# A change to a kernel

A Trainium2 kernel in raw Bass. Each change is traced through the code before it is run; then its result is given, and at the end why.

## The inputs

From the reference program:

~~~python
D_MODEL = 1024
BATCH = 1
SEQ = 256
DEPTH = 1
POOL_WIDTH = D_MODEL // 2
POOL_WINDOWS = (2, 4, 8, 16)
N_POOL_GROUPS = 4
POOL_GROUP = POOL_WIDTH // N_POOL_GROUPS
HEAD_DIM = 64
N_Q_HEADS = (D_MODEL // 2) // HEAD_DIM
N_KV_HEADS = N_Q_HEADS // 4
Q_PER_KV = N_Q_HEADS // N_KV_HEADS
ATTN_WIDTH = N_Q_HEADS * HEAD_DIM
KV_WIDTH = N_KV_HEADS * HEAD_DIM
WINDOW = 128
BLOCK = 128
N_BUCKETS = 32
MAX_DISTANCE = 128
N_EXPERTS = 32
TOP_K = 4
D_FF = D_MODEL
SWIGLU_LIMIT = 7.0
SWIGLU_ALPHA = 1.702
RMS_EPS = 1e-5
IN_WIDTH = POOL_WIDTH + ATTN_WIDTH + 2 * KV_WIDTH + 2 * D_MODEL
SPLITS = (POOL_WIDTH,
          POOL_WIDTH + ATTN_WIDTH,
          POOL_WIDTH + ATTN_WIDTH + KV_WIDTH,
          POOL_WIDTH + ATTN_WIDTH + 2 * KV_WIDTH,
          POOL_WIDTH + ATTN_WIDTH + 2 * KV_WIDTH + D_MODEL)
kernel_name = "hybrid_pool_swa_sink_moe"
_drawn_inputs = setup_inputs
def setup_inputs(seed: int = 0) -> dict:
    key = jax.random.key(seed)
    ks = jax.random.split(key, 20)
    f32 = jnp.float32
    n = lambda k, shape, s: jax.random.normal(k, shape, f32) * s
    return {
        "x": n(ks[0], (BATCH, SEQ, D_MODEL), 1.0),
        "norm1_g": 1.0 + n(ks[1], (DEPTH, D_MODEL), 0.02),
        "w_in": n(ks[2], (DEPTH, D_MODEL, IN_WIDTH), D_MODEL ** -0.5),
        "pool_w": n(ks[3], (DEPTH, N_POOL_GROUPS, POOL_GROUP, POOL_GROUP), POOL_GROUP ** -0.5),
        "pool_scale": 1.0 + n(ks[4], (DEPTH, POOL_WIDTH), 0.02),
        "w_pool_proj": n(ks[5], (DEPTH, POOL_WIDTH, D_MODEL), POOL_WIDTH ** -0.5),
        "sinks": n(ks[6], (DEPTH, N_Q_HEADS), 1.0),
        "w_attn_proj": n(ks[7], (DEPTH, ATTN_WIDTH, D_MODEL), ATTN_WIDTH ** -0.5),
        "w_out": n(ks[8], (DEPTH, D_MODEL, D_MODEL), D_MODEL ** -0.5),
        "norm2_g": 1.0 + n(ks[9], (DEPTH, D_MODEL), 0.02),
        "w_router": n(ks[10], (DEPTH, D_MODEL, N_EXPERTS), D_MODEL ** -0.5),
        "b_router": n(ks[11], (DEPTH, N_EXPERTS), 0.01),
        "w_up": n(ks[12], (DEPTH, N_EXPERTS, D_MODEL, 2 * D_FF), D_MODEL ** -0.5),
        "b_up": n(ks[13], (DEPTH, N_EXPERTS, 2 * D_FF), 0.01),
        "w_down": n(ks[14], (DEPTH, N_EXPERTS, D_FF, D_MODEL), D_FF ** -0.5),
        "b_down": n(ks[15], (DEPTH, N_EXPERTS, D_MODEL), 0.01),
        "rel_bias": n(ks[16], (N_BUCKETS, N_Q_HEADS), 0.5),
        "final_g": 1.0 + n(ks[17], (D_MODEL,), 0.02),
    }
def setup_inputs(seed=0):
    import zlib
    import numpy as np
    out = dict(_drawn_inputs(seed))
    spreads = {}
    factors = {'sinks': 2.829, 'b_up': 8.0, 'b_down': 8.0, 'final_g': 2.871}
    for name, (base, spread) in spreads.items():
        noise = np.random.default_rng([zlib.crc32(name.encode()), seed]).standard_normal(out[name].shape)
        drawn = base * np.exp(spread * noise) if base else spread * noise
        out[name] = __import__('jax').numpy.asarray(drawn.astype(out[name].dtype))
    for name, factor in factors.items():
        out[name] = (out[name] * factor).astype(out[name].dtype)
    return out
~~~

## The kernel

This version passes the check below. Parts that the changes do not touch are left out, as marked.

~~~python
import math
from contextlib import ExitStack
import numpy as np
import concourse.bass as bass
from concourse import mybir
F32 = mybir.dt.float32
I32 = mybir.dt.int32
ALU = mybir.AluOpType
ACT = mybir.ActivationFunctionType
AX = mybir.AxisListType
P = 128
D = 1024
SEQ = 256
TT = SEQ // P
KD = D // P
# ... lines 16 to 19 left out
HEADS, KV_HEADS, HD = 8, 2, 64
ATTN_WIDTH = HEADS * HD
KW = ATTN_WIDTH // P
WINDOW = 128
N_BUCKETS, MAX_DISTANCE = 32, 128
MASKED = -1e30
E, TOP_K = 32, 4
# ... lines 27 to 31 left out
NJ, CH = 4, 512
CF = CH // 2
UNRANKED = 1024.0
R = 10
SLOT = KD * CH
LANDED = 16
C_U, C_KV, C_Q, C_GP, W_POOL, C_GPA, W_ATTN, C_GA, C_GA2, W_OUT0, W_OUT1 = range(11)
# ... lines 39 to 41 left out
GATE_ATTN_AT = GATE_POOL_AT + D
KK, MH = 4, 2
# ... lines 44 to 51 stand in the diff
         + [(f"gate_pool{c}", "dve") for c in range(KD - 1)]
# ... lines 53 to 60 stand in the diff
    d = np.maximum(dist, 1).astype(np.float32)
# ... lines 62 to 72 left out
def hybrid_block_kernel(nc, x, norm1_g, w_in, pool_w, pool_scale, w_pool_proj, sinks, w_attn_proj,
# ... lines 74 to 77 left out
    w_in_d, w_up_d, w_down_d = w_in[0], w_up[0], w_down[0]
    skew = nc.dram_tensor("skew", [HEADS, 3 * WINDOW], F32, kind="Internal").ap()
    with ExitStack() as ctx:
        def sb(name, shape, dt=F32):
            return ctx.enter_context(nc.sbuf_tensor(name, shape, dt))
        def sem(name):
            return ctx.enter_context(nc.semaphore(name))
        ring = sb("ring", [P, R, SLOT])
        bank = [ctx.enter_context(nc.psum_tensor(f"bank{i}", [P, CH], F32)) for i in range(8)]
# ... lines 87 to 98 stand in the diff
        pick = u_buf[:, 0:2 * P].rearrange("p (t s) -> p t s", t=TT)
        spread = u_buf[:, 2 * P:4 * P].rearrange("p (t s) -> p t s", t=TT)
        spreadT = u_buf[:, 4 * P:6 * P]
        extra = u_buf[:, 6 * P:6 * P + 320]
        logits = u_buf[:, D:D + TT * E].rearrange("p (t e) -> p t e", t=TT)
        z_buf = sb("z_buf", [P, D])
# ... lines 105 to 117 stand in the diff
        pwt = pw_buf[:, :].rearrange("p (g d) -> p g d", g=NG)
        bup = pw_buf[:, 0:CH]
        row_buf = sb("row_buf", [P, 2 * P])
        ones, before = row_buf[:, 0:P], row_buf[:, P:2 * P]
        rows = row_buf[:, 0:P].rearrange("p (e s) -> p e s", e=2)
        ident_e = sb("ident_e", [P, E])
        g2x = sb("g2x", [P, KD])
        ident = sb("ident", [P, P])
# ... lines 126 to 128 left out
        rt_buf = sb("rt_buf", [P, KD * E])
        w_rt = rt_buf[:, :].rearrange("p (k e) -> p k e", k=KD)
# ... lines 131 to 138 stand in the diff
        inv_cnt = sb("inv_cnt", [P, NG, PAD])
# ... lines 140 to 143 left out
        served = sb("served", [P, E])
        top = sb("top", [P, TT, 8])
        more = small[:, 36:36 + TT]
# ... lines 147 to 149 left out
        fourths = small[:, 52:52 + TT * TOP_K].rearrange("p (t k) -> p t k", t=TT)
# ... lines 151 to 154 left out
        bias_row = y[0:HEADS, 0:3 * WINDOW]
# ... lines 156 to 164 stand in the diff
        result = x1r
        fin_slot = ALL_LOADS % R
# ... lines 167 to 173 stand in the diff
        skew_written, band_loaded, stored = sem("skew_written"), sem("band_loaded"), sem("stored")
        consts = sem("consts")
        unit_done = sem("unit_done")
# ... lines 177 to 183 stand in the diff
        sig_ready, mixed_ready = sem("sig_ready"), sem("mixed_ready")
        centred, expd_ready = sem("centred"), sem("expd_ready")
        chosen_ready, gates_ready = sem("chosen_ready"), sem("gates_ready")
        extra_ready = sem("extra_ready")
# ... lines 188 to 199 left out
        pick_ready, spread_ready, rows_ready = sem("pick_ready"), sem("spread_ready"), sem("rows_ready")
        gather_done, xg_copied = sem("gather_done"), sem("xg_copied")
        spreadT_done, spreadT_copied = sem("spreadT_done"), sem("spreadT_copied")
        scatter_done = sem("scatter_done")
# ... lines 204 to 209 stand in the diff
        def load_at(n):
# ... lines 211 to 216 stand in the diff
        @block.sync
        def _(sp):
# ... lines 219 to 225 stand in the diff
            def load_expert(slot, load, pair, split=False):
                dst = ring[:, slot, :]
# ... lines 228 to 235 left out
                else:
# ... lines 237 to 240 left out
                    for i, ks in enumerate(parts):
                        for e in range(2):
# ... lines 243 to 251 stand in the diff
            load_w_in(C_GPA, W_IN_LOAD.index(C_GPA))
            load_rows(W_ATTN, w_attn_proj[0])
            sp.wait_ge(unit_done, UNIT["pool1"] + 1)
            for j in range(NJ):
                sp.dma_start(bup[j * E:(j + 1) * E, :], b_up[0][:, j * CH:(j + 1) * CH]).then_inc(bup_loaded, 16)
            sp.wait_ge(unit_done, UNIT["attn1"] + 1)
            load_w_in(C_GA, W_IN_LOAD.index(C_GA))
            load_w_in(C_GA2, W_IN_LOAD.index(C_GA2))
# ... lines 260 to 266 stand in the diff
                    back, g = back + LOADS, g - 1
                kk, m = back // 2, (back - UP_LOADS) // 2
                if back >= UP_LOADS:
                    sp.wait_ge(down_done, MH * g + m + 1)
                elif kk == KK - 1:
                    sp.wait_ge(cols_done, NJ * (g + 1))
                else:
                    sp.wait_ge(up_done, (KK - 1) * g + kk + 1)
            for g in range(PASSES):
# ... lines 276 to 281 stand in the diff
            sp.wait_ge(extra_ready, 1)
            extras = sp.value_load(n_extra[0:1, 0:1], min_val=0, max_val=LISTED)
# ... lines 284 to 303 left out
        def _(pool):
# ... lines 305 to 325 left out
            for step in range(NG):
# ... lines 327 to 331 left out
                nc.gpsimd.tensor_tensor(dst[:, step:NG, PAD:], src[:, step:NG, PAD:],
                                        src[:, step:NG, PAD - far:PAD + SEQ - far], ALU.add).then_inc(summed, 1)
                src = dst
        @block.scalar
# ... lines 336 to 341 stand in the diff
                ins.then_inc(act_step, 1)
                act.wait_ge(act_step, steps[0])
            act.wait_ge(consts, 3)
# ... lines 345 to 363 stand in the diff
                    ins = nc.scalar.activation(pooledT[:, g, :], bank[UNIT[f"pool{i}"] % 8][:, (g % 2) * SEQ:(g % 2 + 1) * SEQ],
                                               ACT.Copy, scale=psc[:, g:g + 1])
                ins.then_inc(emptied["act"], 1)
# ... lines 367 to 382 left out
            for i in range(1, 6, 2):
                u = UNIT[f"probsT{i}"]
                act.wait_ge(unit_done, u + 1)
                dst = probsT1[:, 2 * i:2 * i + 2] if i < 4 else probsT0[:, 4 * (i - 4):4 * (i - 4) + 4]
                dst = dst.rearrange("p h k q -> p (h k q)") if i < 4 else dst.rearrange("p h q -> p (h q)")
# ... lines 388 to 404 stand in the diff
            nc.scalar.activation(expd, dist_max, ACT.Exp).then_inc(expd_ready, 1)
# ... lines 406 to 433 left out
            link(nc.scalar.activation(warm, eps, ACT.Sqrt))
# ... lines 435 to 441 stand in the diff
                                                  scale=1.0 / D))
                    else:
                        nc.scalar.activation(std[:, t:t + 1], ss_half[:, t, 1:2], ACT.Sqrt, bias=late_bias[:, t:t + 1],
                                             scale=1.0 / D).then_inc(std_ready, 1)
        @block.tensor
        def _(pe):
            def begin(name):
                n = UNIT[name]
# ... lines 450 to 471 stand in the diff
                for k in range(kn):
# ... lines 473 to 483 stand in the diff
            project(b[:, 0:SEQ], chunk(C_KV), 0, hT, KD)
# ... lines 485 to 539 left out
            for i in range(2):
# ... lines 541 to 544 left out
                for hp in (2 * i, 2 * i + 1):
                    at = (hp % 2) * SEQ
                    for blk, kt in ((0, 0), (1, 0), (1, 1)):
                        for h in (2 * hp, 2 * hp + 1):
                            lo = HD * (h % 2)
                            rhs = probsT1[:, h, kt, :] if blk else probsT0[:, h, :]
                            ins = nc.tensor.matmul(b[lo:lo + HD, at + blk * P:at + (blk + 1) * P],
                                                   vv[:, kt, HD * (h // 4):HD * (h // 4 + 1)], rhs,
# ... lines 553 to 602 stand in the diff
            nc.tensor.matmul(b[:, 0:E], ones, chosen[:, 1, :], start=False, stop=True).then_inc(unit_done, 1)
            def gather(g, half, b):
                pe.wait_ge(pick_ready, g + 1)
                for k in range(4):
                    for t in range(TT):
                        ins = nc.tensor.matmul(b[:, k * P:(k + 1) * P], x1r[:, t, (4 * half + k) * P:(4 * half + k + 1) * P],
                                               pick[:, t, :], start=(t == 0), stop=(t == TT - 1))
                ins.then_inc(gather_done, 1)
# ... lines 611 to 620 left out
            def down_bias(t):
                for j in range(NJ):
# ... lines 623 to 632 stand in the diff
                if m >= 1:
# ... lines 634 to 637 left out
            def pe_pass(g, slot_load, following, split, first):
                def up(k, j, w):
# ... lines 640 to 646 stand in the diff
                    if kk % 2 == 0:
# ... lines 648 to 653 stand in the diff
                            pe.wait_ge(bdn_loaded, 16 * NJ)
# ... lines 655 to 662 left out
                        turn_spread(g)
# ... lines 664 to 669 stand in the diff
                        for j in range(NJ):
# ... lines 671 to 713 left out
                for q in range(4):
                    t, n = q % 2, q // 2
                    if t == 0:
# ... lines 717 to 728 stand in the diff
                    return ring[:, slot_of(g * LOADS + load), :]
# ... lines 730 to 751 left out
        def _(dve):
            steps = [0]
            def link(ins):
                steps[0] += 1
                ins.then_inc(dve_step, 1)
                dve.wait_ge(dve_step, steps[0])
            def unit(name):
                dve.wait_ge(unit_done, UNIT[name] + 1)
                return bank[UNIT[name] % 8]
            def empties(ins):
                ins.then_inc(emptied["dve"], 1)
# ... lines 763 to 772 stand in the diff
            for g, w in enumerate(POOL_WINDOWS):
                ins = nc.vector.tensor_scalar(inv_cnt[:, g, :], ids0[:, 0:PAD], 1.0, float(w), ALU.add, ALU.min)
            link(ins)
# ... lines 776 to 790 stand in the diff
                empties(nc.vector.tensor_copy(uT[:, 2 * i:2 * i + 2, PAD:], b[:, :].rearrange("p (g t) -> p g t", g=2)))
# ... lines 792 to 847 left out
            for i in range(2):
                b = unit(f"attn{i}")
                empties(nc.vector.tensor_copy(attnT[:, 2 * i:2 * i + 2, :].rearrange("p k (b q) -> p (k b) q", q=P),
# ... lines 851 to 893 stand in the diff
            dve.wait_ge(*emptied_at("ranks"))
# ... lines 895 to 908 left out
            def copy_xg(g, n, b):
                dve.wait_ge(gather_done, g * 2 + (n + 1))
                nc.vector.tensor_tensor(xgT[:, 4 * n:4 * n + 4, :], b[:, :].rearrange("p (k s) -> p k s", k=4),
                                        g2x[:, 4 * n:4 * n + 4].unsqueeze(2).broadcast_to([P, 4, P]), ALU.mult).then_inc(xg_copied, 1)
# ... lines 913 to 928 left out
            def dve_pass(g, following):
# ... lines 930 to 945 left out
                nc.vector.tensor_copy(y[:, CH:2 * CH], down_banks[1][:, :]).then_inc(y1_copied, 1)
                for q in range(4):
# ... lines 948 to 955 stand in the diff
            link(nc.vector.reciprocal(ginv, gsum))
            nc.vector.tensor_tensor(gate[:, :, :], expd, ginv.unsqueeze(2).broadcast_to([P, TT, E]), ALU.mult).then_inc(gates_ready, 1)
# ... lines 958 to 965 stand in the diff
            fuller, best, live = extra[:, 144:160], extra[:, 160:176], extra[:, 176:192]
# ... lines 967 to 987 left out
            for g in range(PASSES):
# ... lines 989 to 994 stand in the diff
# ... lines 995 to 1031 left out
~~~

## The check

Each version is built for the chip and then run in the instruction-level simulator with its race detector on. The run must end, and the outputs must be finite and agree with the reference within bounds. A version can fail by a data race, a semaphore race, a deadlock, NaN or inf, wrong values, a read of memory that it has not written, or a refusal by the build. The simulator fills memory that was never written with NaN and refuses most reads of bytes that still belong to an earlier tile.

## Change 1, to the kernel above

~~~diff
--- before.py
+++ after.py
@@ -44,8 +44,8 @@
 UP_LOADS = 2 * KK
 LOADS = UP_LOADS + 2 * MH
 ALL_LOADS = MIXER_LOADS + PASSES * LOADS
-UNITS = ([("vectors", "dve"), ("bias_rows", "dve")]
-         + [(f"xT{m}", "dve") for m in range(4)]
+UNITS = ([(f"xT{m}", "act") for m in range(4)]
+         + [("rstd_rows", "hT"), ("bias_rows", "dve")]
          + [("u0", "dve"), ("u1", "dve"), ("kv", "dve"), ("q0", "act"), ("q1", "act")]
          + [("pool0", "act"), ("pool1", "act")]
          + [(f"scores1_{i}", "dve") for i in range(4)] + [(f"scores0_{i}", "dve") for i in range(2)]
@@ -53,8 +53,9 @@
          + [(f"probsT{i}", "act" if i % 2 else "dve") for i in range(6)]
          + [(f"gate_pool{KD - 1}", "dve"), ("attn0", "dve"), ("attn1", "dve")]
          + [(f"gate_attn{c}", "dve") for c in range(KD)]
-         + [("out0", "dve"), ("out1", "dve"), ("out2", "dve"), ("x1T0", "dve"), ("x1T1", "dve"), ("logits0", "dve")]
-         + [("x1T2", "dve"), ("out3", "dve"), ("x1T3", "dve"), ("logits1", "dve"), ("ranks", "dve"), ("served", "dve")])
+         + [(f"outT{i}", "x1T") for i in range(4)] + [("logits", "dve")]
+         + [("back0", "act"), ("back1", "act"), ("back2", "x1"), ("back3", "x1")]
+         + [("ranks", "dve"), ("served", "dve")])
 UNIT = {name: n for n, (name, _) in enumerate(UNITS)}
 def t5_bucket(dist):
     max_exact = N_BUCKETS // 2
@@ -87,12 +88,14 @@
         acc = sb("acc", [P, TT, D])
         h_buf = sb("h_buf", [P, 2 * D])
         hT = h_buf[:, :].rearrange("p (k t) -> p k t", k=KD)
-        x1r = h_buf[:, :].rearrange("p (t d) -> p t d", t=TT)
+        x1T = hT
+        hid = h_buf[:, 0:D]
+        hidT = h_buf[:, D:2 * D].rearrange("p (k s) -> p k s", k=KD)
+        squares = h_buf[:, :].rearrange("p (t d) -> p t d", t=TT)
         m_buf = sb("m_buf", [P, 2 * D])
-        xr = m_buf[:, :].rearrange("p (t d) -> p t d", t=TT)
+        diag = m_buf[:, 0:2 * P].rearrange("p (t s) -> p t s", t=TT)
         mixedT = m_buf[:, :].rearrange("p (k t) -> p k t", k=KD)
-        hid = m_buf[:, 0:D]
-        hidT = m_buf[:, D:2 * D].rearrange("p (k s) -> p k s", k=KD)
+        x1r = m_buf[:, :].rearrange("p (t d) -> p t d", t=TT)
         u_buf = sb("u_buf", [P, NG * (PAD + SEQ)])
         uT = u_buf[:, :].rearrange("p (g t) -> p g t", g=NG)
         pooledT = u_buf[:, 0:NG * SEQ].rearrange("p (g t) -> p g t", g=NG)
@@ -105,13 +108,12 @@
         zT = z_buf[:, :].rearrange("p (g t) -> p g t", g=NG)
         attnT = z_buf[:, :].rearrange("p (k t) -> p k t", k=KW)
         xgT = z_buf[:, :].rearrange("p (k s) -> p k s", k=KD)
-        vectors = z_buf[0:2 * KD + KW, 0:P]
-        x1T = [b[:, 0:D].rearrange("p (k t) -> p k t", k=KD) for b in (u_buf, z_buf)]
         y = sb("y", [P, D])
         swi = sb("swi", [P, 3 * CF])
         glu, lin, sig = (swi[:, n * CF:(n + 1) * CF] for n in range(3))
         gateT, gate4 = swi[:, CF:2 * CF], swi[:, 2 * CF:3 * CF].rearrange("p (t j e) -> p t j e", t=TT, j=NJ)
         bmap = swi[0:N_BUCKETS + 1, 0:3 * WINDOW]
+        x1sq = [swi[:, i * SEQ:(i + 1) * SEQ].rearrange("p (t s) -> p t s", t=TT) for i in range(2)]
         route = swi[:, 0:6 * TT * E].rearrange("p (n t e) -> p n t e", n=6, t=TT)
         above, equal, count_eq, chosen, expd, dist_max = (route[:, n] for n in range(6))
         pw_buf = sb("pw_buf", [P, NG * P])
@@ -131,8 +133,7 @@
         bdn = rt_buf[:, 0:CF]
         b_rt = sb("b_rt", [P, E])
         small = sb("small", [P, 128])
-        vecT = small[:, 0:2 * KD + KW]
-        g1, g2, psc = vecT[:, 0:KD], vecT[:, KD:2 * KD], vecT[:, 2 * KD:2 * KD + KW]
+        g1x, psc = small[:, 0:KD], small[:, KD:KD + KW]
         ss, std, rstd = (small[:, 20 + 2 * n:22 + 2 * n] for n in range(3))
         eps, warm = small[:, 26:27], small[:, 27:28]
         snk = small[:, 28:36]
@@ -156,9 +157,10 @@
         scores1 = ring[:, 7, 0:2048].rearrange("p (h k) -> p h k", h=HEADS)
         scores0 = ring[:, 7, 2048:3072].rearrange("p (h k) -> p h k", h=HEADS)
         band = ring[:, 8, 0:2048].rearrange("p (h k) -> p h k", h=HEADS)
-        qT = ring[:, 8, 2048:3072].rearrange("p (k t) -> p k t", k=KW)
-        kT = ring[:, 8, 3072:3584].rearrange("p (k t) -> p k t", k=KV_HEADS)
-        vv = ring[:, 8, 3584:3840].rearrange("p (t d) -> p t d", t=TT)
+        xT = ring[:, 8, 2048:4096].rearrange("p (k t) -> p k t", k=KD)
+        qT = ring[:, 7, 3072:4096].rearrange("p (k t) -> p k t", k=KW)
+        kT = ring[:, 9, 3072:3584].rearrange("p (k t) -> p k t", k=KV_HEADS)
+        vv = ring[:, 9, 3584:3840].rearrange("p (t d) -> p t d", t=TT)
         probsT1 = ring[:, 9, 0:2048].rearrange("p (h k q) -> p h k q", h=HEADS, k=2)
         probsT0 = ring[:, 9, 2048:3072].rearrange("p (h q) -> p h q", h=HEADS)
         sums = [ring[:, 9, n * 1088:(n + 1) * 1088].rearrange("p (g t) -> p g t", g=NG) for n in range(2)]
@@ -167,7 +169,7 @@
         fin_g = ring[:, fin_slot, 0:D]
         full = [sem(f"slot{i}_full") for i in range(R)]
         x_loaded = [sem("x0_loaded"), sem("x1_loaded")]
-        vec_loaded, bias_in_loaded = sem("vec_loaded"), sem("bias_in_loaded")
+        g1x_loaded, psc_loaded, bias_in_loaded = sem("g1x_loaded"), sem("psc_loaded"), sem("bias_in_loaded")
         pw_loaded, sinks_loaded, router_loaded = sem("pw_loaded"), sem("sinks_loaded"), sem("router_loaded")
         bup_loaded, bdn_loaded, fin_loaded = sem("bup_loaded"), sem("bdn_loaded"), sem("fin_loaded")
         g2x_loaded = sem("g2x_loaded")
@@ -177,7 +179,10 @@
         emptied = {"dve": sem("emptied_by_dve"), "act": sem("emptied_by_act")}
         dve_step, act_step, pool_step = sem("dve_step"), sem("act_step"), sem("pool_step")
         std_ready, rstd_ready = sem("std_ready"), sem("rstd_ready")
-        xr_ready, x1r_ready = sem("xr_ready"), sem("x1r_ready")
+        diag_ready, hT_ready, x1r_ready = sem("diag_ready"), sem("hT_ready"), sem("x1r_ready")
+        x1_copied = sem("x1_copied")
+        xT_moved, w_out0_done, first_done = sem("xT_moved"), sem("w_out0_done"), sem("first_done")
+        w_rt_ready, x1T_ready, x1sq_ready, x1sq_done = sem("w_rt_ready"), sem("x1T_ready"), sem("x1sq_ready"), sem("x1sq_done")
         summed = sem("summed")
         z_ready, negmax_ready = sem("z_ready"), sem("negmax_ready")
         exp_ready, probs_ready = sem("exp_ready"), sem("probs_ready")
@@ -204,6 +209,12 @@
         added = sem("added")
         result_ready = sem("result_ready")
         def emptied_at(name):
+            if name == "rstd_rows":
+                return hT_ready, KD
+            if name.startswith("outT"):
+                return x1T_ready, int(name[4:]) + 5
+            if name in ("back2", "back3"):
+                return x1_copied, int(name[4:]) - 1
             n = UNIT[name]
             by = UNITS[n][1]
             return emptied[by], sum(b == by for _, b in UNITS[:n + 1])
@@ -211,6 +222,9 @@
             return full[n % R], LANDED * (n // R + 1)
         up_banks, down_banks, turn_bank, gather_bank = bank[0:4], bank[4:6], bank[6], bank[7]
         scatter_banks = [bank[6], bank[7], bank[4], bank[5]]
+        def x1_columns(j):
+            t, half = j % 2, j // 2
+            return acc[:, t, :].rearrange("p (q k) -> p k q", k=KD)[:, 4 * half:4 * half + 4, :]
         def slot_of(load):
             return (MIXER_LOADS + load) % R
         block = ctx.enter_context(nc.Block())
@@ -219,7 +233,7 @@
             def load_w_in(n, c):
                 wide = min(CH, w_in_d.shape[1] - c * CH)
                 sp.dma_start(ring[:, n % R, 0:KD * wide].rearrange("p (k n) -> p k n", k=KD),
-                             w_in_d[:, c * CH:c * CH + wide].rearrange("(k p) n -> p k n", p=P)).then_inc(full[n % R], LANDED)
+                             w_in_d[:, c * CH:c * CH + wide].rearrange("(p k) n -> p k n", p=P)).then_inc(full[n % R], LANDED)
             def load_rows(n, src):
                 sp.dma_start(ring[:, n % R, :].rearrange("p (k n) -> p k n", n=D),
                              src.rearrange("(k p) n -> p k n", p=P)).then_inc(full[n % R], LANDED)
@@ -243,9 +257,6 @@
                             sp.dma_start(dst[:, e, ks, :], src[:, e, ks, :]).then_inc(tail_landed[n + i], 16)
             for t in range(TT):
                 sp.dma_start(acc[:, t, :], x_d[t]).then_inc(x_loaded[t], 16)
-            sp.dma_start(vectors[0:KD, :], norm1_g[0].rearrange("(k p) -> k p", p=P)).then_inc(vec_loaded, 16)
-            sp.dma_start(vectors[KD:2 * KD, :], norm2_g[0].rearrange("(k p) -> k p", p=P)).then_inc(vec_loaded, 16)
-            sp.dma_start(vectors[2 * KD:2 * KD + KW, :], pool_scale[0].rearrange("(k p) -> k p", p=P)).then_inc(vec_loaded, 16)
             for n in (C_U, C_KV, C_Q, C_GP):
                 load_w_in(n, W_IN_LOAD.index(n))
             load_rows(W_POOL, w_pool_proj[0])
@@ -260,7 +271,7 @@
             load_rows(W_OUT0, w_out[0][0:CH, :])
             load_rows(W_OUT1, w_out[0][CH:D, :])
             last_use = ["gate_pool1", "q1", "gate_pool5", "gate_pool7", "gate_attn1", "gate_attn7",
-                        "gate_attn5", "gate_attn7", "out3", "out3"]
+                        "gate_attn5", "gate_attn7", "gate_attn7", "outT3"]
             def wait_freed(g, load):
                 back = load - R
                 if back < 0:
@@ -276,6 +287,10 @@
                 for load in range(LOADS):
                     if g == 0 and load < R:
                         sp.wait_ge(unit_done, UNIT[last_use[load]] + 1)
+                        if load == 7:
+                            sp.wait_ge(xT_moved, 2)
+                        if load == 8:
+                            sp.wait_ge(w_out0_done, 1)
                     else:
                         wait_freed(g, load)
                     load_expert(slot_of(g * LOADS + load), load, g, split=(g == PASSES - 1))
@@ -336,6 +351,7 @@
         def _(act):
             act.dma_start(rel[0:N_BUCKETS, :], rel_bias).then_inc(bias_in_loaded, 16)
             act.dma_start(bmap, buckets).then_inc(bias_in_loaded, 16)
+            act.dma_start(g1x, norm1_g[0].rearrange("(p k) -> p k", p=P)).then_inc(g1x_loaded, 16)
             steps = [0]
             def link(ins):
                 steps[0] += 1
@@ -345,19 +361,24 @@
             link(nc.scalar.activation(warm, eps, ACT.Sqrt))
             for t in range(TT):
                 act.wait_ge(x_loaded[t], 16)
-                link(nc.scalar.activation(xr[:, t, :], acc[:, t, :], ACT.Square, accum_out=ss[:, t:t + 1]))
+                link(nc.scalar.activation(squares[:, t, :], acc[:, t, :], ACT.Square, accum_out=ss[:, t:t + 1]))
                 nc.scalar.activation(std[:, t:t + 1], ss[:, t:t + 1], ACT.Sqrt, bias=eps,
                                      scale=1.0 / D).then_inc(std_ready, 1)
+            for m in range(4):
+                act.wait_ge(unit_done, UNIT[f"xT{m}"] + 1)
+                nc.scalar.copy(xT[:, 2 * m:2 * m + 2, :].rearrange("p k t -> p (k t)"), bank[UNIT[f"xT{m}"] % 8][:, :]).then_inc(emptied["act"], 1)
             act.dma_start(pwt, pool_w[0].rearrange("g c d -> c g d")).then_inc(pw_loaded, 16)
             act.dma_start(snk, sinks[0].partition_broadcast(P)).then_inc(sinks_loaded, 16)
-            act.dma_start(w_rt, w_router[0].rearrange("(k p) e -> p k e", p=P)).then_inc(router_loaded, 16)
+            act.dma_start(w_rt, w_router[0].rearrange("(p k) e -> p k e", p=P)).then_inc(router_loaded, 16)
             act.dma_start(b_rt[:, :], b_router[0].partition_broadcast(P)).then_inc(router_loaded, 16)
+            act.dma_start(psc, pool_scale[0].rearrange("(k p) -> p k", p=P), allow_slow_non_contiguous=True).then_inc(psc_loaded, 16)
             act.dma_start(g2x[:, :], norm2_g[0].rearrange("(p k) -> p k", p=P)).then_inc(g2x_loaded, 16)
             for i in range(2):
                 act.wait_ge(unit_done, UNIT[f"q{i}"] + 1)
                 nc.scalar.mul(qT[:, 2 * i:2 * i + 2, :].rearrange("p k (b q) -> p (k b) q", q=P),
                               bank[UNIT[f"q{i}"] % 8][:, :].rearrange("p (b q) -> p b q", q=P)[:, :, ::-1],
                               HD ** -0.5).then_inc(emptied["act"], 1)
+            act.wait_ge(psc_loaded, 16)
             for i in range(2):
                 act.wait_ge(unit_done, UNIT[f"pool{i}"] + 1)
                 for g in (2 * i, 2 * i + 1):
@@ -388,17 +409,26 @@
                 nc.scalar.copy(dst, bank[u % 8][:, :]).then_inc(emptied["act"], 1)
             for c in range(KD - 1, 2 * KD):
                 gate_sigmoid(c)
+            act.wait_ge(unit_done, UNIT[f"gate_attn{KD - 1}"] + 1)
+            nc.scalar.copy(x1T[:, KD // 2:KD, :], xT[:, KD // 2:KD, :]).then_inc(xT_moved, 1)
             link(nc.scalar.activation(warm, eps, ACT.Sqrt))
-            for t in range(TT):
-                act.wait_ge(*emptied_at(f"out{2 * t + 1}"))
-                link(nc.scalar.activation(x1r[:, t, :], acc[:, t, :], ACT.Square, accum_out=ss[:, t:t + 1]))
-                nc.scalar.activation(std[:, t:t + 1], ss[:, t:t + 1], ACT.Sqrt, bias=eps,
-                                     scale=1.0 / D).then_inc(std_ready, 1)
-                act.wait_ge(rstd_ready, TT + t + 1)
-                nc.scalar.activation(x1r[:, t, :].rearrange("p (k q) -> p k q", k=KD), acc[:, t, :].rearrange("p (q k) -> p k q", k=KD),
-                                     ACT.Copy, scale=rstd[:, t:t + 1]).then_inc(x1r_ready, 1)
+            for c in range(KD):
+                act.wait_ge(x1T_ready, c + 1)
+                if c >= 2:
+                    act.wait_ge(x1sq_done, c - 1)
+                nc.scalar.activation(x1sq[c % 2], x1T[:, c, :].rearrange("p (t s) -> p t s", t=TT), ACT.Square).then_inc(x1sq_ready, 1)
+            act.wait_ge(unit_done, UNIT["logits"] + 1)
+            nc.scalar.activation(std[:, 0:TT], bank[UNIT["logits"] % 8][:, TT * E:TT * E + TT], ACT.Sqrt, bias=eps,
+                                 scale=1.0 / D).then_inc(std_ready, TT)
+            act.wait_ge(rstd_ready, 2 * TT)
+            for j in range(4):
+                t, half = j % 2, j // 2
+                act.wait_ge(unit_done, UNIT[f"back{j}"] + 1)
+                nc.scalar.activation(x1r[:, t, half * CH:(half + 1) * CH], bank[UNIT[f"back{j}"] % 8][:, :], ACT.Copy,
+                                     scale=rstd[:, t:t + 1]).then_inc(x1r_ready, 1)
+            for j in range(2):
+                nc.scalar.copy(x1_columns(j), bank[UNIT[f"back{j}"] % 8][:, :].rearrange("p (k q) -> p k q", k=4)).then_inc(emptied["act"], 1)
             link(nc.scalar.activation(warm, eps, ACT.Exp))
-            act.wait_ge(unit_done, UNIT["logits1"] + 1)
             for j in range(NJ):
                 act.dma_start(bdn[j * E:(j + 1) * E, :], b_down[0][:, j * CF:(j + 1) * CF]).then_inc(bdn_loaded, 16)
             act.wait_ge(centred, 1)
@@ -435,7 +465,7 @@
             for n in range(2):
                 for t in range(TT):
                     act.wait_ge(added, (extras + PASSES) * 4 + (2 * n + t - 3))
-                    link(nc.scalar.activation(xr[:, t, n * CH:(n + 1) * CH], acc[:, t, n * CH:(n + 1) * CH], ACT.Square,
+                    link(nc.scalar.activation(squares[:, t, n * CH:(n + 1) * CH], acc[:, t, n * CH:(n + 1) * CH], ACT.Square,
                                               accum_out=ss_half[:, t, n:n + 1]))
                     if n == 0:
                         link(nc.scalar.activation(late_bias[:, t:t + 1], ss_half[:, t, 0:1], ACT.Identity, bias=eps,
@@ -450,22 +480,24 @@
                 if n >= 8:
                     pe.wait_ge(*emptied_at(UNITS[n - 8][0]))
                 return bank[n % 8]
-            pe.wait_ge(vec_loaded, 48)
             pe.wait_ge(consts, 4)
-            b = begin("vectors")
-            nc.tensor.transpose(b[:, 0:2 * KD + KW], vectors, ident[0:2 * KD + KW, 0:2 * KD + KW]).then_inc(unit_done, 1)
+            bs = [begin(f"xT{m}") for m in range(4)]
+            for t in range(TT):
+                pe.wait_ge(x_loaded[t], 16)
+                for k in range(KD):
+                    ins = nc.tensor.transpose(bs[k // 2][:, (k % 2) * SEQ + t * P:(k % 2) * SEQ + (t + 1) * P],
+                                              acc[:, t, k:D:KD], ident[:, :])
+                    if t == TT - 1 and k % 2 == 1:
+                        ins.then_inc(unit_done, 1)
+            pe.wait_ge(consts, 8)
+            b = begin("rstd_rows")
+            for t in range(TT):
+                pe.wait_ge(diag_ready, t + 1)
+                ins = nc.tensor.matmul(b[:, t * P:(t + 1) * P], ones, diag[:, t, :], start=True, stop=True)
+            ins.then_inc(unit_done, 1)
             pe.wait_ge(bias_in_loaded, 32)
             b = begin("bias_rows")
             nc.tensor.matmul(b[0:HEADS, 0:3 * WINDOW], rel, bmap, start=True, stop=True).then_inc(unit_done, 1)
-            for m in range(4):
-                b = begin(f"xT{m}")
-                for k in (2 * m, 2 * m + 1):
-                    for t in range(TT):
-                        if m == 0 and k == 0:
-                            pe.wait_ge(xr_ready, t + 1)
-                        ins = nc.tensor.transpose(b[:, (k % 2) * SEQ + t * P:(k % 2) * SEQ + (t + 1) * P],
-                                                  xr[:, t, k * P:(k + 1) * P], ident[:, :])
-                ins.then_inc(unit_done, 1)
             def chunk(n, wide=CH):
                 return ring[:, n % R, 0:KD * wide].rearrange("p (k n) -> p k n", k=KD)
             def project(dst, w, c, rhs, kn):
@@ -473,11 +505,14 @@
                     ins = nc.tensor.matmul(dst, w[:, k, c * P:(c + 1) * P], rhs[:, k, :], start=(k == 0), stop=(k == kn - 1))
                 return ins
             pe.wait_ge(*load_at(C_U))
-            pe.wait_ge(*emptied_at("xT3"))
             for i in range(2):
                 b = begin(f"u{i}")
                 for c in (2 * i, 2 * i + 1):
-                    ins = project(b[:, (c % 2) * SEQ:(c % 2 + 1) * SEQ], chunk(C_U), c, hT, KD)
+                    for k in range(KD):
+                        if c == 0:
+                            pe.wait_ge(hT_ready, k + 1)
+                        ins = nc.tensor.matmul(b[:, (c % 2) * SEQ:(c % 2 + 1) * SEQ], chunk(C_U)[:, k, c * P:(c + 1) * P], hT[:, k, :],
+                                               start=(k == 0), stop=(k == KD - 1))
                 ins.then_inc(unit_done, 1)
             pe.wait_ge(*load_at(C_KV))
             b = begin("kv")
@@ -553,50 +588,58 @@
                                                    start=(kt == 0), stop=(blk == kt))
                 ins.then_inc(unit_done, 1)
             gated("gate_attn", GATE_ATTN_AT, W_ATTN, attnT, range(KD), "attn1")
-            def out_unit(q):
-                t, n = q // 2, q % 2
-                b = begin(f"out{q}")
-                for k in range(KD):
-                    if q == 0:
-                        pe.wait_ge(mixed_ready, k + 1)
-                    w = ring[:, (W_OUT0 + k // 4) % R, :].rearrange("p (k n) -> p k n", n=D)
-                    ins = nc.tensor.matmul(b[:, :], mixedT[:, k, t * P:(t + 1) * P], w[:, k % 4, n * CH:(n + 1) * CH],
-                                           start=(k == 0), stop=(k == KD - 1))
-                ins.then_inc(unit_done, 1)
-            def turn_x1(t, half):
-                pe.wait_ge(*emptied_at(f"out{2 * t + half}"))
-                b = begin(f"x1T{2 * t + half}")
-                for k in range(4):
-                    ins = nc.tensor.transpose(b[:, k * P:(k + 1) * P],
-                                              acc[:, t, (4 * half + k) * P:(4 * half + k + 1) * P], ident[:, :])
-                ins.then_inc(unit_done, 1)
-            def logits_part(b, t, half):
-                pe.wait_ge(*emptied_at(f"x1T{2 * t + half}"))
-                for k in range(4 * half, 4 * half + 4):
-                    ins = nc.tensor.matmul(b[:, 0:E], x1T[t][:, k, :], w_rt[:, k, :], start=(k == 0), stop=(k == KD - 1))
+            outs = [begin(f"outT{i}") for i in range(4)]
+            def out_part(c, k):
+                w = ring[:, (W_OUT0 + k // 4) % R, :].rearrange("p (k n) -> p k n", n=D)
+                return nc.tensor.matmul(outs[c % 4][:, (c // 4) * SEQ:(c // 4 + 1) * SEQ], w[:, k % 4, c:D:KD], mixedT[:, k, :],
+                                        start=(k == 0 and c < 4), stop=(k == KD - 1), skip_group_check=True)
+            pe.wait_ge(*load_at(W_OUT0))
+            for k in range(4):
+                pe.wait_ge(mixed_ready, k + 1)
+                for c in range(KD):
+                    ins = out_part(c, k)
+            ins.then_inc(w_out0_done, 1)
+            logit_bank = begin("logits")
+            def logits_part(c):
+                pe.wait_ge(x1T_ready, c + 1)
+                for t in range(TT):
+                    nc.tensor.matmul(logit_bank[:, t * E:(t + 1) * E], x1T[:, c, t * P:(t + 1) * P], w_rt[:, c, :],
+                                     start=(c == 0 and t == 0), stop=(c == KD - 1), skip_group_check=True)
+                pe.wait_ge(x1sq_ready, c + 1)
+                for t in range(TT):
+                    ins = nc.tensor.matmul(logit_bank[:, TT * E + t:TT * E + t + 1], x1sq[c % 2][:, t, :], ones[:, 0:1],
+                                           start=False, stop=(c == KD - 1), skip_group_check=True)
                 return ins
-            pe.wait_ge(*load_at(W_OUT0))
+            def turn_back(j, ks):
+                t, half = j % 2, j // 2
+                for k in ks:
+                    ins = nc.tensor.transpose(bank[UNIT[f"back{j}"] % 8][:, k * P:(k + 1) * P],
+                                              x1T[:, 4 * half + k, t * P:(t + 1) * P], ident[:, :])
+                return ins
             pe.wait_ge(*load_at(W_OUT1))
-            pe.wait_ge(router_loaded, 32)
-            for q in range(3):
-                out_unit(q)
-            for half in range(2):
-                turn_x1(0, half)
-            b = begin("logits0")
-            logits_part(b, 0, 0)
-            logits_part(b, 0, 1).then_inc(unit_done, 1)
-            turn_x1(1, 0)
-            out_unit(3)
-            b = begin("logits1")
-            logits_part(b, 1, 0)
-            turn_x1(1, 1)
-            logits_part(b, 1, 1).then_inc(unit_done, 1)
+            pe.wait_ge(mixed_ready, KD)
+            for c in range(KD):
+                if c >= 4:
+                    pe.wait_ge(x1T_ready, c - 3)
+                for k in range(4, KD):
+                    ins = out_part(c, k)
+                ins.then_inc((first_done, unit_done)[c // 4], 1)
+                if c == 1:
+                    pe.wait_ge(w_rt_ready, 1)
+                if c >= 1:
+                    logits_part(c - 1).then_inc(x1sq_done, 1)
+            begin("back0")
+            turn_back(0, range(3))
+            logits_part(KD - 1).then_inc(unit_done, 1)
+            turn_back(0, [3]).then_inc(unit_done, 1)
+            for j in range(1, 4):
+                begin(f"back{j}")
+                turn_back(j, range(4)).then_inc(unit_done, 1)
             pe.wait_ge(consts, 10)
             pe.wait_ge(chosen_ready, 1)
             b = begin("ranks")
             nc.tensor.matmul(b[:, 0:E], before, chosen[:, 0, :], start=True, stop=True)
             nc.tensor.matmul(b[:, E:2 * E], ones, chosen[:, 0, :], start=True, stop=False)
-            pe.wait_ge(chosen_ready, TT)
             nc.tensor.matmul(b[:, E:2 * E], before, chosen[:, 1, :], start=False, stop=True).then_inc(unit_done, 1)
             b = begin("served")
             nc.tensor.matmul(b[:, 0:E], ones, chosen[:, 0, :], start=True, stop=False)
@@ -623,10 +666,10 @@
                     ins = nc.tensor.matmul(bank[4 + j][:, 0:CF], gateT[j * E:(j + 1) * E, t * P:(t + 1) * P], bdn[j * E:(j + 1) * E, :],
                                            start=True, stop=True)
                 ins.then_inc(bias_done, 1)
-            def up_bias(g):
+            def up_bias(g, start=True):
                 pe.wait_ge(rows_ready, g + 1)
                 for j in range(NJ):
-                    nc.tensor.matmul(up_banks[j][:, :], row_buf[j * E:(j + 1) * E, 0:P], bup[j * E:(j + 1) * E, :], start=True,
+                    nc.tensor.matmul(up_banks[j][:, :], row_buf[j * E:(j + 1) * E, 0:P], bup[j * E:(j + 1) * E, :], start=start,
                                      stop=False, skip_group_check=True)
             def turn_hid(g, m):
                 pe.wait_ge(hid_ready, g * NJ + 2 * (m + 1))
@@ -640,7 +683,7 @@
                     for e in range(2):
                         ins = nc.tensor.matmul(up_banks[j][e * SLOTS:(e + 1) * SLOTS, :], xgT[:, k, e * SLOTS:(e + 1) * SLOTS],
                                                w[e].rearrange("p (k n) -> p k n", k=2)[:, k % 2, j * CH:(j + 1) * CH],
-                                               start=False, stop=(k == KD - 1), skip_group_check=True)
+                                               start=(first and k == 0), stop=(k == KD - 1), skip_group_check=True)
                     return ins
                 for kk in range(KK):
                     w = [slot_load(2 * kk + e) for e in range(2)]
@@ -648,6 +691,10 @@
                         pe.wait_ge(xg_copied, g * 2 + (kk // 2 + 1))
                     if first:
                         if kk == 1:
+                            pe.wait_ge(bup_loaded, 16 * NJ)
+                            up_bias(g, start=False)
+                            gather(g, 1, turn_bank)
+                            pe.wait_ge(*emptied_at("served"))
                             turn_spread(g)
                             turn_gate()
                         if kk == 2:
@@ -664,6 +711,8 @@
                     if kk < KK - 1:
                         for k in (2 * kk, 2 * kk + 1):
                             for j in range(NJ):
+                                if first and k == 0:
+                                    pe.wait_ge(*emptied_at(f"back{j}"))
                                 ins = up(k, j, w)
                         ins.then_inc(up_done, 1)
                     else:
@@ -717,12 +766,8 @@
                         pe.wait_ge((y0_copied, y1_copied)[n], g + 1)
                     nc.tensor.matmul(scatter_banks[q][:, :], spreadT[:, t * P:(t + 1) * P], y[:, n * CH:(n + 1) * CH],
                                      start=True, stop=True).then_inc(scatter_done, 1)
-            pe.wait_ge(x1r_ready, TT)
+            pe.wait_ge(x1r_ready, 4)
             gather(0, 0, gather_bank)
-            pe.wait_ge(*emptied_at("served"))
-            gather(0, 1, turn_bank)
-            pe.wait_ge(bup_loaded, 16 * NJ)
-            up_bias(0)
             def main_load(g):
                 def slot_load(load):
                     pe.wait_ge(*load_at(MIXER_LOADS + g * LOADS + load))
@@ -763,10 +808,19 @@
             def invert_std(t, first):
                 dve.wait_ge(std_ready, first + t + 1)
                 nc.vector.reciprocal(rstd[:, t:t + 1], std[:, t:t + 1]).then_inc(rstd_ready, 1)
-            b = unit("vectors")
-            empties(nc.vector.tensor_copy(vecT, b[:, 0:2 * KD + KW]))
-            b = unit("bias_rows")
-            empties(nc.vector.tensor_copy(bias_row, b[0:HEADS, 0:3 * WINDOW]))
+            dve.wait_ge(consts, 4)
+            for t in range(TT):
+                invert_std(t, 0)
+                dve.wait_ge(rstd_ready, t + 1)
+                nc.vector.tensor_scalar(diag[:, t, :], ident[:, :], rstd[:, t:t + 1], None, ALU.mult).then_inc(diag_ready, 1)
+            dve.wait_ge(g1x_loaded, 16)
+            b = unit("rstd_rows")
+            for k in range(KD):
+                dve.wait_ge(*emptied_at(f"xT{k // 2}"))
+                ins = nc.vector.scalar_tensor_tensor(hT[:, k, :], xT[:, k, :], g1x[:, k:k + 1], b[:, 0:SEQ], ALU.mult, ALU.mult)
+                ins.then_inc(hT_ready, 1)
+            dve.wait_ge(hT_ready, KD)
+            empties(nc.vector.tensor_copy(bias_row, unit("bias_rows")[0:HEADS, 0:3 * WINDOW]))
             dve.wait_ge(consts, 9)
             nc.vector.tensor_reduce(ident_e[:, :], ident[:, :].rearrange("p (j e) -> p e j", j=NJ), AX.X, ALU.add)
             link(nc.vector.tensor_copy(ids0[:, :], ids_i))
@@ -776,15 +830,6 @@
             link(nc.vector.reciprocal(inv_cnt[:, :, :], inv_cnt[:, :, :]))
             link(nc.vector.tensor_scalar(ids0[:, :], ids0[:, :], -UNRANKED, None, ALU.add))
             link(nc.vector.tensor_copy(ids[:, :], ids0[:, :]))
-            for t in range(TT):
-                invert_std(t, 0)
-                dve.wait_ge(rstd_ready, t + 1)
-                nc.vector.tensor_scalar(xr[:, t, :], acc[:, t, :], rstd[:, t:t + 1], None, ALU.mult).then_inc(xr_ready, 1)
-            dve.wait_ge(*emptied_at("vectors"))
-            for m in range(4):
-                b = unit(f"xT{m}")
-                empties(nc.vector.tensor_tensor(hT[:, 2 * m:2 * m + 2, :], b[:, :].rearrange("p (k t) -> p k t", k=2),
-                                                g1[:, 2 * m:2 * m + 2].unsqueeze(2).broadcast_to([P, 2, SEQ]), ALU.mult))
             dve.wait_ge(consts, 7)
             for i in range(2):
                 b = unit(f"u{i}")
@@ -851,43 +896,45 @@
                                               b[:, :].rearrange("p (b q) -> p b q", q=P)[:, :, ::-1]))
             for c in range(KD):
                 gated("gate_attn", c, KD + c)
-            def add_out(q):
-                t, n = q // 2, q % 2
-                b = unit(f"out{q}")
-                empties(nc.vector.tensor_tensor(acc[:, t, n * CH:(n + 1) * CH], acc[:, t, n * CH:(n + 1) * CH], b[:, :], ALU.add))
-            def copy_x1T(t, half):
-                b = unit(f"x1T{2 * t + half}")
-                empties(nc.vector.tensor_tensor(x1T[t][:, 4 * half:4 * half + 4, :], b[:, :].rearrange("p (k t) -> p k t", k=4),
-                                                g2[:, 4 * half:4 * half + 4].unsqueeze(2).broadcast_to([P, 4, P]), ALU.mult))
-            def choose(t):
-                invert_std(t, TT)
-                dve.wait_ge(rstd_ready, TT + t + 1)
-                b = unit(f"logits{t}")
-                empties(nc.vector.scalar_tensor_tensor(logits[:, t, :], b[:, 0:E], rstd[:, t:t + 1], b_rt[:, :], ALU.mult, ALU.add))
-                dve.wait_ge(*emptied_at(f"logits{t}"))
-                link(nc.vector.max(top[:, t, :], logits[:, t, :]))
-                fourth = top[:, t, TOP_K - 1:TOP_K]
-                nc.vector.tensor_tensor(fourths[:, t, :], top[:, t, 0:TOP_K], fourth.broadcast_to([P, TOP_K]), ALU.is_equal)
-                nc.vector.tensor_tensor(above[:, t, :], logits[:, t, :], fourth.broadcast_to([P, E]), ALU.is_gt)
-                link(nc.vector.tensor_tensor(equal[:, t, :], logits[:, t, :], fourth.broadcast_to([P, E]), ALU.is_equal))
-                nc.vector.tensor_reduce(more[:, t:t + 1], fourths[:, t, :], AX.X, ALU.add)
-                link(nc.vector.tensor_tensor_scan(count_eq[:, t, :], ones[:, 0:E], equal[:, t, :], 0.0, ALU.mult, ALU.add))
-                link(nc.vector.scalar_tensor_tensor(equal[:, t, :], count_eq[:, t, :], more[:, t:t + 1], equal[:, t, :],
-                                                    ALU.is_le, ALU.mult))
-                nc.vector.tensor_tensor(chosen[:, t, :], above[:, t, :], equal[:, t, :], ALU.add).then_inc(chosen_ready, 1)
+            dve.wait_ge(unit_done, UNIT[f"gate_attn{KD - 1}"] + 1)
+            nc.vector.tensor_copy(x1T[:, 0:KD // 2, :], xT[:, 0:KD // 2, :]).then_inc(xT_moved, 1)
             dve.wait_ge(router_loaded, 32)
+            dve.wait_ge(g2x_loaded, 16)
+            nc.vector.tensor_tensor(w_rt, w_rt, g2x[:, :].unsqueeze(2).broadcast_to([P, KD, E]), ALU.mult).then_inc(w_rt_ready, 1)
+            dve.wait_ge(xT_moved, 2)
+            for c in range(KD):
+                b = bank[UNIT[f"outT{c % 4}"] % 8]
+                if c < 4:
+                    dve.wait_ge(first_done, c + 1)
+                else:
+                    dve.wait_ge(unit_done, UNIT[f"outT{c - 4}"] + 1)
+                nc.vector.tensor_tensor(x1T[:, c, :], x1T[:, c, :], b[:, (c // 4) * SEQ:(c // 4 + 1) * SEQ], ALU.add).then_inc(x1T_ready, 1)
             dve.wait_ge(consts, 9)
-            for q in range(3):
-                add_out(q)
-            for half in range(2):
-                copy_x1T(0, half)
-            choose(0)
-            copy_x1T(1, 0)
-            add_out(3)
-            copy_x1T(1, 1)
-            choose(1)
+            b = unit("logits")
+            dve.wait_ge(std_ready, 2 * TT)
+            nc.vector.reciprocal(rstd[:, 0:TT], std[:, 0:TT]).then_inc(rstd_ready, TT)
+            dve.wait_ge(rstd_ready, 2 * TT)
+            nc.vector.scalar_tensor_tensor(logits[:, 0, :], b[:, 0:E], rstd[:, 0:1], b_rt[:, :], ALU.mult, ALU.add)
+            ins = nc.vector.scalar_tensor_tensor(logits[:, 1, :], b[:, E:2 * E], rstd[:, 1:2], b_rt[:, :], ALU.mult, ALU.add)
+            empties(ins)
+            dve.wait_ge(*emptied_at("logits"))
+            nc.vector.max(top[:, 0, :], logits[:, 0, :])
+            link(nc.vector.max(top[:, 1, :], logits[:, 1, :]))
+            fourth = top[:, :, TOP_K - 1:TOP_K]
+            nc.vector.tensor_tensor(fourths, top[:, :, 0:TOP_K], fourth.broadcast_to([P, TT, TOP_K]), ALU.is_equal)
+            nc.vector.tensor_tensor(above, logits, fourth.broadcast_to([P, TT, E]), ALU.is_gt)
+            link(nc.vector.tensor_tensor(equal, logits, fourth.broadcast_to([P, TT, E]), ALU.is_equal))
+            nc.vector.tensor_reduce(more, fourths, AX.X, ALU.add)
+            for t in range(TT):
+                ins = nc.vector.tensor_tensor_scan(count_eq[:, t, :], ones[:, 0:E], equal[:, t, :], 0.0, ALU.mult, ALU.add)
+            link(ins)
+            for t in range(TT):
+                ins = nc.vector.scalar_tensor_tensor(equal[:, t, :], count_eq[:, t, :], more[:, t:t + 1], equal[:, t, :],
+                                                     ALU.is_le, ALU.mult)
+            link(ins)
+            nc.vector.tensor_tensor(chosen, above, equal, ALU.add).then_inc(chosen_ready, 1)
             nc.vector.tensor_tensor(dist_max, logits, top[:, :, 0:1].broadcast_to([P, TT, E]), ALU.subtract).then_inc(centred, 1)
-            dve.wait_ge(chosen_ready, TT)
+            dve.wait_ge(chosen_ready, 1)
             b = unit("ranks")
             empties(nc.vector.scalar_tensor_tensor(rank[:, :, :].rearrange("p t e -> p (t e)"), chosen.rearrange("p t e -> p (t e)"),
                                                    -UNRANKED, b[:, 0:2 * E], ALU.mult, ALU.add))
@@ -948,8 +995,13 @@
                     dve.wait_ge(scatter_done, g * 4 + (q + 1))
                     add(q)
             build_pick(0)
+            for j in range(2, 4):
+                dve.wait_ge(x1r_ready, j + 1)
+                nc.vector.tensor_copy(x1_columns(j), unit(f"back{j}")[:, :].rearrange("p (k q) -> p k q", k=4)).then_inc(x1_copied, 1)
             empties(nc.vector.tensor_copy(served[:, :], unit("served")[:, 0:E]))
             build_rows(0)
+            dve.wait_ge(g2x_loaded, 16)
+            copy_xg(0, 0, gather_bank)
             dve.wait_ge(expd_ready, 1)
             link(nc.vector.tensor_tensor(expd, expd, chosen, ALU.mult))
             link(nc.vector.tensor_reduce(gsum, expd, AX.X, ALU.add))
@@ -958,8 +1010,6 @@
             dve.wait_ge(gates_ready, 1)
             nc.vector.tensor_copy(gate4, gate[:, :, :].unsqueeze(2).broadcast_to([P, TT, NJ, E])).then_inc(gate4_ready, 1)
             build_spread(0, 0)
-            dve.wait_ge(g2x_loaded, 16)
-            copy_xg(0, 0, gather_bank)
             copy_xg(0, 1, turn_bank)
             n_codes = ROUNDS * PASSES
             code, want, left = extra[:, 0:n_codes], extra[:, 48:48 + n_codes], extra[:, 96:96 + n_codes]
@@ -989,6 +1039,7 @@
                 if g < PASSES - 1:
                     prepare(g)
                 if g == 0:
+                    dve.wait_ge(*emptied_at("back1"))
                     for t in range(TT):
                         add_bias(t)
                 dve_pass(g, following=(g < PASSES - 1))
~~~

### Trace

1. Hunks in order.
- `UNITS`: xT0..3=0..3 (act), rstd_rows=4, bias_rows=5, u0=6, u1=7, kv=8, q0=9, q1=10, pool0/1=11/12, scores1=13..16, scores0=17/18, gate_pool0..6=19..25, probsT=26..31, gate_pool7=32, attn=33/34, gate_attn0..7=35..42, outT0..3=43..46, logits=47, back0..3=48..51, ranks=52, served=53.
- Aliases: `x1T`, `hid`, `hidT`, `squares` in `h_buf`; `diag`, `x1r` in `m_buf`; `x1sq` in `swi[0:512]`; `g1x`, `psc` in `small[0:12]`.
- Ring: `xT` slot 8 [2048:4096], `qT` slot 7 [3072:4096], `kT`/`vv` slot 9 [3072:3840].
- New semaphores; `emptied_at` special cases; `x1_columns`.
- Loads use `(p k)`; `last_use` and two extra SP waits.
- ACT, PE and DVE get a new norm 1, a transposed output projection, logits, and turn-back; `up_bias` moves to kk==1.

2. Banks (n % 8): outT0..3 → 3,4,5,6; logits → 7; back0..3 → 0,1,2,3; ranks → 4; served → 5; gate_attn7 → 2.

3. Slot 9 overlap. `sums[n]` covers n·1088, so two entries end at 2176; `probsT0` ends at 3072. `kT` starts at 3072, clear of both. `qT` starts where `scores0` ends. W_OUT1 = 10 → slot 0; W_OUT0 = 9 → slot 9, whose load comes after `UNIT["attn1"] + 1`, after the PE reads of `kT`/`vv`. Whether MIXER_LOADS is 11 is left out; with 11, load 7 → slot 8 (`xT`, guarded by `xT_moved` 2), load 8 → slot 9 (`w_out0_done`), load 9 → slot 0 (`outT3`). These match.

4. Norm 1. ACT writes `squares` (h_buf) under `link`; DVE writes `hT` after rstd_rows ← diag_ready ← rstd ← std_ready 2, so squares are finished first. xT banks 0..3 signal at t=1, k=1,3,5,7: unit_done 1..4. DVE reads bank 4 while ACT reads banks 0..3: different banks. `begin("pool1")` (12) waits `hT_ready` 8. `diag` in m_buf is read by unit 4, long before `mixedT` is written. `scalar_tensor_tensor` has one PSUM tensor input, which is legal. Layout: `acc[:, t, k:D:KD]` gives feature 8p+k, matching `(p k)` in `w_in`, `g1x`, `w_rt`, `g2x`. Without xr, `bias_row` copy follows `hT_ready` 8; ACT's xT copies need only units 0..3, so no cycle.

5. Output projection flags. Order k=0: c=0..3 start in banks 3..6 columns 0:256; c=4..7 write columns 256:512 without start. The Trainium skill, PSUM — Partial Sum Buffer, says a first matmul clears the bits of the whole bank, and later groups in disjoint columns overwrite: correct. Logit bank 7: only c=0,t=0 starts; columns 32:64, 64, 65 find clear bits and overwrite. `begin("logits")` waits for unit 39 to be emptied.

6. Bank sharing in the second half. PE c=0 finishes bank 3 [0:256], first_done 1; DVE reads it, x1T_ready 1. PE's next write to bank 3 is c=4, after `x1T_ready` ≥ 1. c=5 waits 2 (bank 4), c=7 waits 4 (bank 6). DVE c=4 reads bank 3 after unit_done 44, and PE touches bank 3 again at back3, after `emptied_at("outT0")` = x1T_ready 5. unit_done is 43 after gate_attn7, then 44..47 from c=4..7, 48 from logits, 49..52 from back. Consistent.

7. x1T writes. `x1T` overwrites `hT` after unit_done 43, which PE raises after its last `hT` read. DVE's adds wait `xT_moved` 2, both increments needed. `x1sq[0:512]` in `swi`: `sig` is [512:768]; whether `gated` uses glu/lin is left out; ACT's first square follows x1T_ready 1, after DVE's gated work in program order plus the PE chain through `mixed_ready` 8. Double buffer: c=2 waits x1sq_done 1 from `logits_part(0)`; c=7 waits 6, raised by c−1=5. No cycle, since `logits_part(c-1)` needs only x1sq_ready c.

8. Bank 7, ACT against DVE. ACT reads columns 64:66 after unit 48, `std_ready` +2 → 4; DVE waits std_ready 4 before reading the bank. Ordered. `route` overwrites `swi[0:384]` after unit 48, where the last `x1sq` read ends.

9. Turn-back. `begin("back0")` waits unit 40 emptied; `turn_back(0, range(3))` reads x1T chunks 0..2, ready since x1T_ready 7. back2/3 read chunks 4..7, covered by x1T_ready 8 in `logits_part(7)`. ACT writes `x1r` over `mixedT` after unit 49; all out_part matmuls are earlier. Banks 2, 3: DVE reads after `x1r_ready` 3, 4, the ACT read of the same bank. Banks 0, 1 are read by ACT only. Column mapping: bank column k·128+q is feature 8q+4·half+k, equal to `x1_columns` and to the old `x1r` layout.

10. acc writes. `x1_columns(0/1)` by ACT write k 0..3 of each group of 8; DVE writes k 4..7 for the same t: interleaved but disjoint elements. `add_bias` waits `emptied_at("back1")`. For DVE's own x1_columns writes, `add_bias` follows with many links between; its body is left out. Earlier reads of acc (squares, transposes) finished long before.

11. ranks/served. Bank 4 after x1T_ready 6, bank 5 after 7. `chosen_ready` now increments once; both waits use 1. DVE pairs: logits[0] unlinked but `emptied_at("logits")` waits on the following instruction's completion, the same pattern as the linked pairs already used; `dist_max` read `top` after links.

12. First pass. `gather(0, 0, bank 7)` needs pick_ready, raised after DVE emptied logits: safe. Up banks 0..3 at k=0 wait `emptied_at(back j)`: back0/1 ACT counts, back2/3 x1_copied 1, 2. `start=(first and k == 0)`: e=0 clears partitions 0..63, e=1 partitions 64..127 (SLOTS is left out; `rows` splits 128 into e=2, so 64): separate quadrants. `up_bias(start=False)` then accumulates over 128 partitions where all bits are set. The four `up_bias` matmuls are row tiles 0,32,64,96 into different banks; each follows a full-row matmul into the same bank from k=1, with the last (j=3) adjacent to none of its own bank except through queue order; `pe.wait_ge(rows_ready)` sits between but is not a completion wait. The skill measures the collision for row tiles of one tiling mode; for mixed modes it does not say. A possible flag, unproven.

13. gather(0,1) into bank 6 at kk==1: DVE's last read of bank 6 is x1T_ready 8. Then `turn_spread(g)` and `turn_gate()` follow; their banks and waits are left out. At kk=2, `xg_copied` 2 needs `copy_xg(0,1)`, which follows `build_spread(0,0)` on DVE and needs gather_done 2, raised before turn_spread. `copy_xg(0,1)` writes xgT chunks 4..7, while PE reads chunks 0..3. DVE order: build_rows, copy_xg(0,0), so xg_copied 1 needs only gather 0. No cycle. If turn_spread writes bank 6, it needs `xg_copied` 2; the earlier order placed gather(0,1) before it as well, with the same DVE order of spread then copy.

14. `hid` now in h_buf: written after up matmuls, after the turn-backs read x1T. Final `squares` in h_buf come after `added`, after the last down matmuls; `result = x1r` in m_buf is now distinct from them. `bdn` over `w_rt`: the removed `logits1` wait is replaced by the earlier wait on `UNIT["logits"] + 1`. `psc` uses an explicit non-contiguous flag and is awaited by ACT.

15. Weighing. No certain fault is found. The riskiest new accesses are the shared out banks, closed by `pe.wait_ge(x1T_ready, c - 3)`, and banks 2/3, closed by `dve.wait_ge(x1r_ready, j + 1)`. Residual risk is a race flag on the interleaved acc writes or `up_bias` ordering. The version is expected to pass.

Verdict before the run: it passes the check (chance of passing: 66 in 100).

### Result

The version passed the check. It also gave the right result on a Trainium2 chip.

## Why change 1 passed

A near version failed with a data race:

~~~text
PsumBankConflict: PSUM bank conflict (core 0): DVE READ(bank3) and the earlier PE WRITE(bank3) both use PSUM bank 3, partitions 0-31, and nothing orders them: the earlier instruction is PE instruction #407 and engine DVE is only synchronized with PE instructions through #403.
Prior Instruction I-1628 :  PE Matmult out=[dt.float32@bank3_set+256:[[512, 128], [1, 256]]] in=[dt.float32@m_buf_set+1792:[[2048, 128], [1, 256]], dt.float32@ring_set+3073:[[40960, 128], [8, 128]]] start_tensor_calc=False stop_tensor_calc=True tile_size=(128, 128) tile_position=(0, 0)  update:S[unit_done]++1
[cut]
~~~

From that version to this one (the hunks that bear on the fault; 2 others are left out):

~~~diff
--- before.py
+++ after.py
@@ -592,6 +592,6 @@
             def out_part(c, k):
                 w = ring[:, (W_OUT0 + k // 4) % R, :].rearrange("p (k n) -> p k n", n=D)
-                return nc.tensor.matmul(outs[c // 2][:, (c % 2) * SEQ:(c % 2 + 1) * SEQ], w[:, k % 4, c:D:KD], mixedT[:, k, :],
-                                        start=(k == 0), stop=(k == KD - 1), skip_group_check=True)
+                return nc.tensor.matmul(outs[c % 4][:, (c // 4) * SEQ:(c // 4 + 1) * SEQ], w[:, k % 4, c:D:KD], mixedT[:, k, :],
+                                        start=(k == 0 and c < 4), stop=(k == KD - 1), skip_group_check=True)
             pe.wait_ge(*load_at(W_OUT0))
             for k in range(4):
@@ -605,9 +605,9 @@
                 for t in range(TT):
                     nc.tensor.matmul(logit_bank[:, t * E:(t + 1) * E], x1T[:, c, t * P:(t + 1) * P], w_rt[:, c, :],
-                                     start=(c == 0), stop=(c == KD - 1), skip_group_check=True)
+                                     start=(c == 0 and t == 0), stop=(c == KD - 1), skip_group_check=True)
                 pe.wait_ge(x1sq_ready, c + 1)
                 for t in range(TT):
                     ins = nc.tensor.matmul(logit_bank[:, TT * E + t:TT * E + t + 1], x1sq[c % 2][:, t, :], ones[:, 0:1],
-                                           start=(c == 0), stop=(c == KD - 1), skip_group_check=True)
+                                           start=False, stop=(c == KD - 1), skip_group_check=True)
                 return ins
             def turn_back(j, ks):
@@ -620,7 +620,9 @@
             pe.wait_ge(mixed_ready, KD)
             for c in range(KD):
+                if c >= 4:
+                    pe.wait_ge(x1T_ready, c - 3)
                 for k in range(4, KD):
                     ins = out_part(c, k)
-                ins.then_inc((even_done, unit_done)[c % 2], 1)
+                ins.then_inc((first_done, unit_done)[c // 4], 1)
                 if c == 1:
                     pe.wait_ge(w_rt_ready, 1)
@@ -902,10 +904,10 @@
             dve.wait_ge(xT_moved, 2)
             for c in range(KD):
-                b = bank[UNIT[f"outT{c // 2}"] % 8]
-                if c % 2 == 0:
-                    dve.wait_ge(even_done, c // 2 + 1)
+                b = bank[UNIT[f"outT{c % 4}"] % 8]
+                if c < 4:
+                    dve.wait_ge(first_done, c + 1)
                 else:
-                    dve.wait_ge(unit_done, UNIT[f"outT{c // 2}"] + 1)
-                nc.vector.tensor_tensor(x1T[:, c, :], x1T[:, c, :], b[:, (c % 2) * SEQ:(c % 2 + 1) * SEQ], ALU.add).then_inc(x1T_ready, 1)
+                    dve.wait_ge(unit_done, UNIT[f"outT{c - 4}"] + 1)
+                nc.vector.tensor_tensor(x1T[:, c, :], x1T[:, c, :], b[:, (c // 4) * SEQ:(c // 4 + 1) * SEQ], ALU.add).then_inc(x1T_ready, 1)
             dve.wait_ge(consts, 9)
             b = unit("logits")
~~~

The output projection puts two 256-column chunks in each of banks 3..6, and DVE reads a finished chunk while PE continues with later ones. The deciding rule comes from the Trainium skill, PSUM — Partial Sum Buffer: two engines on one bank and quadrant collide even on disjoint columns.

In the near version `outs[c // 2]` placed c=0 and c=1 in bank 3. DVE read c=0 after `even_done` 1 while PE was writing c=1. The message fits: DVE is synchronized through #403, and #407, four matmuls later, writes `bank3_set+256` with weights `ring_set+3073` (k % 4 = 3, c=1) and increments `unit_done`. The cut message does not print the read. The c=1 add waits on the `unit_done` that #407 itself raises, so the read of bank 3 synchronized only through #403 is the c=0 add.

Here `outs[c % 4]` sends c=1..3 to banks 4..6, and `pe.wait_ge(x1T_ready, c - 3)` holds each c of 4..7 until DVE has read chunk c − 4 from the same bank. That wait is already implied: `logits_part(c - 2)`, issued in the iteration before, waits for `x1T_ready` ≥ c − 1. The bank mapping is what removes the conflict. DVE's second read of each bank waits on `unit_done` 44..47.

The near version also had `start=(k == 0)` for both halves of a bank and `start=(c == 0)` on four logit groups; by the same page a later start clears the earlier group's bits, so wrong sums would follow. The passing version starts once per bank.

The trace in hindsight. Step 6 decided it: the pairing c, c+4 per bank and `x1T_ready` ≥ c − 3 are the lines the near version lacked. Steps 6 and 15 credit the wait without noting that the earlier wait in `logits_part` already covers it. Step 5 closed the start flags.

Steps resting on left-out lines: 3 (MIXER_LOADS assumed 11), 7 (body of `gated`), 10 (`add_bias`), 12 (SLOTS inferred as 64), 13 (`turn_spread`, closed by comparison with the earlier order), 14. Step 11 closed the unlinked pair on existing usage.

The pass settles that the checker flags neither the interleaved `acc` writes nor the `up_bias` order; the correct chip result shows no harm from them in that run.

To carry over. When several matmul chunks are packed into one PSUM bank and another engine drains them one by one, map each chunk to its bank and check that PE's next write to that bank and quadrant waits for the read, or the read for that write, disjoint columns included. Check also that only the first matmul issued in the bank and quadrant carries start while the groups are open together.
